# A change to a kernel

A Trainium2 kernel in raw Bass. Each change is traced through the code before it is run; then its result is given, and at the end why.

## The inputs

From the reference program:

~~~python
D_MODEL = 1024
BATCH = 1
SEQ = 512
DEPTH = 1
M_HEADS = 4
M_HEAD_DIM = 128
M_WIDTH = M_HEADS * M_HEAD_DIM
CONV_W = 4
CHUNK = 128
A_HEADS = 8
A_HEAD_DIM = 64
A_WIDTH = A_HEADS * A_HEAD_DIM
DIL_PATTERNS = ((128, 1), (512, 4), (2048, 16))
N_BUCKETS = 32
MAX_DISTANCE = 2048
MIX_WIDTH = M_WIDTH + A_WIDTH
IN_SIZES = (M_WIDTH, M_WIDTH, M_WIDTH, M_HEADS, M_HEADS, A_WIDTH, A_WIDTH, A_WIDTH)
IN_COLS = 3 * M_WIDTH + 2 * M_HEADS + 3 * A_WIDTH
PEER_HEADS = 8
N_KEYS = 128
N_EXPERTS = N_KEYS * N_KEYS
PEER_QDIM = 256
PEER_TOPK = 16
PEER_BLOCK = 128
EPS = 1e-6
DEPTH_2 = 2
CTX_LEN = 256
GRID_W = 64
N_MIXERS = 3
HEAD_DIM = 64
N_HEADS = D_MODEL // HEAD_DIM
N_KV_HEADS = max(1, N_HEADS // 4)
NA_WIN_H = 8
NA_WIN_W = 16
NA_QCOLS = 16
NA_KCOLS = NA_QCOLS + NA_WIN_W
SWA_RADIUS = 128
Q_BLOCK = 128
ROPE_THETA = 10000.0
D_FF = ((8 * D_MODEL // 3 + 127) // 128) * 128
CONV_W_2 = 3
RMS_EPS = 1e-6
NEG_INF = -1e30
N_LAYERS_NA = (DEPTH_2 + N_MIXERS - 1) // N_MIXERS
def setup_inputs(seed=0):
    out = dict(first_inputs(seed))
    for name, value in second_inputs(seed + 1).items():
        if name != "x":
            out[name + "_2"] = value
    return out
def setup_inputs(seed=0):
    import zlib
    import numpy as np
    out = dict(_drawn_inputs(seed))
    spreads = {}
    factors = {'norm1_g': 3.17,
     'conv_b': 4.444,
     'ig_b': 64.0,
     'mh_norm_g': 7.935,
     'skip_m': 8.0,
     'qn_g': 8.0,
     'kn_g': 8.0,
     'norm2_g': 8.0,
     'w_query': 4.022,
     'sub_keys1': 4.097,
     'sub_keys2': 4.085,
     'expert_u': 4.453,
     'expert_v': 4.028,
     'g_attn_2': 8.0,
     'g_ffn_2': 7.183,
     'na_g_q_2': 8.0,
     'na_g_k_2': 8.0,
     'na_rpb_2': 6.71,
     'swa_g_q_2': 8.0,
     'swa_g_k_2': 21.662,
     'swa_sink_2': 8.0,
     'ffn_conv_b_2': 7.74}
    for name, (base, spread) in spreads.items():
        noise = np.random.default_rng([zlib.crc32(name.encode()), seed]).standard_normal(out[name].shape)
        drawn = base * np.exp(spread * noise) if base else spread * noise
        out[name] = jnp.asarray(drawn.astype(out[name].dtype))
    for name, factor in factors.items():
        out[name] = (out[name] * factor).astype(out[name].dtype)
    return out
~~~

## The kernel

This version passes the check below. Parts that the changes do not touch are left out, as marked.

~~~python
import numpy as np
import concourse.bass as bass
from concourse import mybir
F32 = mybir.dt.float32
U32 = mybir.dt.uint32
FR = mybir.dt.float32r
ALU = mybir.AluOpType
ACT = mybir.ActivationFunctionType
AX_X = mybir.AxisListType.X
P = 128
BANK = 512
D = 1024
KD = D // P
SEQ = 512
CTX = 256
TOK = SEQ + CTX
TILES = SEQ // P
ALL_TILES = TOK // P
EPS = 1e-6
NEG = -1e30
RING = 4
M_HEADS = 4
CHUNKS = SEQ // P
UNITS = CHUNKS * M_HEADS
DIL_HEADS = 8
HEAD = 64
# ... lines 27 to 32 left out
KV_HEADS = 4
# ... lines 34 to 38 left out
FF_CHUNKS = D_FF // P
# ... lines 40 to 50 left out
    out, at = {}, 0
# ... lines 52 to 61 left out
BIG = H_HIGH + KD * TOK
H_LOW = 47064
FREE = BIG + 3 * KD * TOK
class Chain:
    def __init__(self, sem):
        self.sem, self.n = sem, 0
# ... lines 68 to 76 left out
        self.sem, self.base = sem, 0
    def at(self, n):
        return n + self.base
class Core:
    def __init__(self, nc):
# ... lines 82 to 87 left out
        self.weights_in = [Signal(nc.alloc_semaphore(f"weights_in{r}")) for r in range(RING)]
# ... lines 89 to 98 left out
        self.w_high, self.w_low, self.x_high, self.x_low = (self.shared(s) for s in ("w_high", "w_low", "x_high", "x_low"))
    def place(self, name, at, *shape, dtype=F32, rows=P):
        n = int(np.prod(shape))
        assert at + n <= SBUF_FLOATS, (name, at + n, SBUF_FLOATS)
        return self.nc.alloc_sbuf_tensor_at(name, [rows, *shape], dtype, offset=SBUF_START + 4 * at)
    def sem(self, name):
        return self.nc.alloc_semaphore(name)
    def shared(self, name):
        if name not in self.signals:
            self.signals[name] = Signal(self.nc.alloc_semaphore(name))
        return self.signals[name]
# ... lines 110 to 112 left out
        at, n = CONSTS[name]
# ... lines 114 to 129 left out
    def __init__(self, k, pieces, at=PICKS_AT, buffers=None, direct=1):
        k.names += 1
        self.k, self.nc, self.pieces, self.width, self.direct = k, k.nc, pieces, sum(n for _, n in pieces), direct
# ... lines 133 to 161 left out
    nc.tensor.matmul(bank, w_high, x_high, start=first, stop=False)
    nc.tensor.matmul(bank, w_high, x_low, start=False, stop=False)
    return nc.tensor.matmul(bank, w_low, x_high, start=False, stop=last)
class Ahead:
# ... lines 166 to 176 left out
        self.raw = [k.place(f"ahead_raw{k.names}_{r}", at, self.kp, P) for r, at in enumerate(raw_at)]
        self.high, self.low = ([k.place(f"ahead_{s}{k.names}_{r}", split_at[2 * i + r], self.kp, P, dtype=FR) for r in range(2)]
                               for i, s in enumerate(("high", "low")))
        self.loaded = [k.shared(f"ahead_in{r}") for r in range(self.n)]
        self.rounded, self.ready = k.shared("ahead_high"), k.shared("ahead_low")
        self.at = [s.base for s in self.loaded], self.rounded.base, self.ready.base
        for s, n in [(s, 16) for s in self.loaded] + [(s, self.n - self.first) for s in (self.rounded, self.ready)]:
            s.base += n
    def load(self, sp, split=0, last_runs=0):
        for r in list(range(self.first, self.n)) + list(range(self.first)):
            if self.left and self.left[r] is not None:
                sp.wait_ge(self.k.w_low.sem, split - self.left[r])
# ... lines 189 to 191 left out
            sp.dma_start(self.raw[r][:, :, :], source).then_inc(self.loaded[r].sem, 16)
    def round(self, act, r):
        act.wait_ge(self.loaded[r].sem, self.at[0][r] + 16)
        self.nc.scalar.activation(self.high[r][:, :, :], self.raw[r][:, :, :], ACT.Copy).then_inc(self.rounded.sem, 1)
    def subtract(self, pool, r):
# ... lines 197 to 201 left out
    def wait_exact(self, pe):
        pe.wait_ge(self.loaded[0].sem, self.at[0][0] + 16)
def product(k, block, w, n_chunks, k_chunks, pieces, high, low, at, epilogue, scalar=None, full=None, norm=None, parts=1,
# ... lines 205 to 209 left out
    raw = [k.place(f"w_raw{k.names}_{r}", at + r * kp * P, kp, P) for r in range(n_raw)]
# ... lines 211 to 214 left out
    w_high, w_low = (ahead.high, ahead.low) if ahead else (
# ... lines 216 to 219 left out
    width = sum(n for _, n in pieces)
# ... lines 221 to 226 left out
    def _(sp):
        if norm and norm.loads:
            norm.loads.x(sp)
        def load(it, r):
            sp.wait_ge(k.w_low.sem, k.w_low.at(it * RING + (r + 1)))
# ... lines 232 to 234 left out
            sp.dma_start(raw[r % n_raw][:, :, :], source).then_inc(k.weights_in[r % n_raw].sem, 16)
        if ahead:
            sp.wait_ge(k.w_low.sem, k.w_low.at(0))
        for r in range(done):
            sp.sem_inc(k.weights_in[r % n_raw].sem, 16)
        for r in range(done, RING):
            load(0, r)
            if r == 0:
                sp.wait_ge(k.weights_in[0].sem, k.weights_in[0].at(16))
# ... lines 244 to 258 left out
    def _(act):
# ... lines 260 to 263 left out
        def round_weights(it, r):
            act.wait_ge(k.weights_in[r % n_raw].sem, k.weights_in[r % n_raw].at(it * (16 * parts) + 16 * (r // n_raw + 1)))
            if not (isinstance(it, int) and it * RING + r < 2):
                act.wait_ge(k.product_done.sem, k.product_done.at((it * RING + (r - 1)) * n_pieces))
            nc.scalar.activation(w_high[r % 2][:, :, :], raw[r % n_raw][:, :, :], ACT.Copy).then_inc(k.w_high.sem, 1)
        if ahead:
            act.wait_ge(k.w_low.sem, k.w_low.at(0))
            act.sem_inc(k.w_high.sem, done)
        if norm:
            norm.squares(act)
            norm.factor(act)
            if not ahead:
                act.sem_inc(k.w_high.sem, 1)
# ... lines 277 to 280 left out
        elif full is not None:
            for c in range(k_chunks):
                nc.scalar.activation(high[:, c, 0:width], full[:, c, 0:width], ACT.Copy).then_inc(k.x_high.sem, 1)
# ... lines 284 to 325 left out
    def _(pool):
        def weights_low(it, r):
            pool.wait_ge(k.w_high.sem, k.w_high.at(it * RING + (r + 1)))
            nc.gpsimd.tensor_tensor(w_low[r % 2][:, :, :], raw[r % n_raw][:, :, :], w_high[r % 2][:, :, :].bitcast(F32), ALU.subtract
                                    ).then_inc(k.w_low.sem, 1)
# ... lines 331 to 338 left out
        pool.sem_inc(k.w_low.sem, n_raw + unsplit)
# ... lines 340 to 362 left out
    def _(pe):
        def chunk(it, r):
            pe.wait_ge(k.w_low.sem, k.w_low.at(it * RING + (n_raw + r + 1)))
# ... lines 366 to 376 left out
        def chunk_exact():
            if ahead:
                ahead.wait_exact(pe)
            else:
                pe.wait_ge(k.weights_in[0].sem, k.weights_in[0].at(16))
# ... lines 382 to 443 left out
class Modulation:
    def __init__(self, k, t, jobs, cond_at, at, small_at=None):
# ... lines 446 to 449 left out
        self.ring = [k.place(f"mod_w{k.names}_{r}", at + r * D, D) for r in range(MOD_RING)]
# ... lines 451 to 454 left out
    def block(self, i, it, r):
        first, step, _ = self.jobs[i]
        return it * (RING * step) + (first + r * step)
    def load(self, sp, it, r):
        n = len(self.jobs)
        for i in range(n):
            j = r * n + i
            sp.wait_ge(self.used.sem, self.used.at(it * (RING * n) + (j + 1)))
            sp.dma_start(self.ring[j % MOD_RING][:, :], self.w[self.block(i, it, r)]).then_inc(self.w_in[j % MOD_RING].sem, 16)
    def load_cond(self, act):
        act.dma_start(self.cond[:, :, :], self.c.rearrange("p (c d) -> p c d", d=D)).then_inc(self.cond_in.sem, 16)
# ... lines 466 to 474 left out
        for i, (_, _, conds) in enumerate(self.jobs):
# ... lines 476 to 500 left out
class Norm:
# ... lines 502 to 505 left out
        self.width = sum(n for _, n in pieces)
# ... lines 507 to 525 left out
    def scalar(self, act):
        k, nc = self.k, self.nc
        if self.shift is not None:
            for c in range(KD):
                act.wait_ge(self.h_ready.sem, self.h_ready.at(c + 1))
                for i, (t0, n) in enumerate(self.pieces):
# ... lines 532 to 534 left out
        for c in range(KD):
            act.wait_ge(self.exact_ready.sem, self.exact_ready.at(c + 1))
            nc.scalar.activation(k.h_high[:, c, 0:self.width], self.h[:, c, 0:self.width], ACT.Copy).then_inc(k.x_high.sem, 1)
    def wait_exact(self, pe, c):
        pe.wait_ge(self.exact_ready.sem, self.exact_ready.at(c + 1))
    def tensor(self, pe):
# ... lines 541 to 544 left out
        for c in range(0, KD, 2):
            pe.wait_ge(self.pair_ready.sem, self.pair_ready.at(c // 2 + 1))
            for i, (t0, n) in enumerate(self.pieces):
                mm = self.nc.tensor.matmul(k.psum[:, i, 0:n], k.const("ones"), self.sq[:, c, t0:t0 + n], start=(c == 0), stop=(c == KD - 2))
        mm.then_inc(self.sum_ready.sem, 1)
    def vector(self, dve):
# ... lines 551 to 562 left out
        for i, (t0, n) in enumerate(pieces[0:1] if self.v_context is not None else pieces):
            ins = nc.vector.tensor_scalar(self.v[:, t0:t0 + n], k.psum[:, i, 0:n], 1.0 / D, EPS, ALU.mult, ALU.add)
# ... lines 565 to 567 left out
        def scaled(c):
            for i, (t0, n) in enumerate(pieces):
# ... lines 570 to 573 left out
        for c in range(KD):
            dve.wait_ge(k.x_high.sem, k.x_high.at(c + 1))
            nc.vector.tensor_tensor(k.h_low[:, c, 0:w], self.h[:, c, 0:w], k.h_high[:, c, 0:w].bitcast(F32), ALU.subtract).then_inc(k.x_low.sem, 1)
    def count(self):
        if self.loads:
            for s, n in [(self.sq_ready, KD), (self.pair_ready, KD // 2)] + [(s, 16) for s in self.loads.x_in]:
                s.base += n
        if self.shift is not None:
# ... lines 582 to 588 stand in the diff
    raw = [k.place(f"rows_w{k.names}_{r}", at + r * step, step) for r in range(RING)]
    high, low = ([k.place(f"rows_{s}{k.names}_{r}", at + (RING * i + r) * step, step, dtype=FR) for r in range(RING)]
                 for i, s in ((1, "high"), (2, "low")))
    taken = k.shared("rows_taken")
    steps = [(b, c) for b in range(n_blocks) for c in range(KD)]
    with nc.Block() as block:
        @block.sync
        def _(sp):
# ... lines 597 to 603 stand in the diff
                x.sync_last(sp)
        @block.gpsimd
        def _(pool):
            for x in beside:
                x.gpsimd(pool)
# ... lines 609 to 615 stand in the diff
            for s in range(RING - 1):
                round_rows(s)
            for s, (b, c) in enumerate(steps):
                if s + RING - 1 < len(steps):
                    round_rows(s + RING - 1)
                if c == KD - 1:
                    for i in range(tiles):
                        act.wait_ge(k.product_done.sem, k.product_done.at(s * tiles + i + 1))
                        for place, n0, n in out(b, i):
                            ins = nc.scalar.activation(place, k.psum[:, (b * tiles + i) % n_banks, n0:n0 + n], ACT.Copy)
                        ins.then_inc(taken.sem, 1)
                for x in beside:
# ... lines 628 to 637 stand in the diff
        def _(pe):
            for s, (b, c) in enumerate(steps):
                pe.wait_ge(k.w_low.sem, k.w_low.at(s + 1))
                for i in range(tiles):
                    job = b * tiles + i
                    if c == 0 and job >= n_banks:
                        pe.wait_ge(taken.sem, taken.at(job - n_banks + 1))
                    t = slice(i * P, (i + 1) * P)
                    split_product(nc, k.psum[:, job % n_banks, 0:width], k.h_high[:, c, t], k.h_low[:, c, t], high[s % RING][:, 0:width], low[s % RING][:, 0:width],
                                  c == 0, c == KD - 1).then_inc(k.product_done.sem, 1)
# ... lines 648 to 654 stand in the diff
    taken.base += n_blocks * tiles
    for x in beside:
        x.count()
class First:
    def __init__(self, k):
        self.pT = k.place("projT", BIG, 16, SEQ)
        self.v_aug = k.place("v_aug", 24576, UNITS, P + 1)
        self.va = k.place("va", 26640, CHUNKS, BANK)
# ... lines 663 to 667 left out
FIRST_ROWS_AT, FIRST_WIDTH = 28800, (2 * BANK + 2 * M_HEADS) // 3
DIL_TAB_AT = 41896
class Cell:
    def __init__(self, k, t, f):
        self.k, self.nc, self.t, self.f = k, k.nc, t, f
        at = PICKS_AT
# ... lines 674 to 714 left out
    def sync_last(self, sp):
        pass
    def gpsimd(self, pool):
        pass
    def scalar(self, act, s):
        nc, f = self.nc, self.f
        if s - 1 in self.QK:
# ... lines 722 to 724 left out
            if i % 2 == 0:
                nc.scalar.activation(self.q_of(h), self.k.psum[:, 5, :], ACT.Copy).then_inc(self.qk_taken, 1)
            else:
                nc.scalar.activation(self.kT[:, 2 * h:2 * h + 2, :], self.k.psum[:, 5, :].rearrange("p (a b) -> p a b", b=CTX), ACT.Copy, scale=M_SCALE).then_inc(self.qk_taken, 1)
# ... lines 729 to 743 left out
        if s == 21:
            act.wait_ge(self.rows_turned, 1)
            nc.scalar.activation(self.cols[:, 0:3, :].rearrange("p a u -> p (a u)"), self.turned[:, 0:3 * UNITS], ACT.Exp)
            nc.scalar.activation(self.cols[:, 3, :], self.turned[:, 3 * UNITS:4 * UNITS], ACT.Copy).then_inc(self.cols_ready, 1)
# ... lines 748 to 788 left out
    def vector(self, dve, s):
# ... lines 790 to 815 left out
        if s == 10:
            dve.wait_ge(self.soft_ready, 1)
            nc.vector.tensor_tensor(self.lf[:, :], self.lf[:, :], self.soft[:, :], ALU.subtract).then_inc(self.lf_ready, 1)
# ... lines 819 to 825 left out
        if s == 16:
# ... lines 827 to 834 left out
            nc.vector.tensor_tensor(self.decay_line[:, :], self.m_line[:, 0:UNITS], self.t_line[:, :], ALU.subtract).then_inc(self.line_ready, 1)
        if s == 19:
# ... lines 837 to 843 left out
            nc.vector.tensor_tensor(self.leastT[:, :], self.lowT[:, :], self.bT[:, :], ALU.subtract).then_inc(self.rows_ready, 1)
# ... lines 845 to 855 left out
def stage_mlstm(k, f, cell):
# ... lines 857 to 861 left out
    at = FIRST_ROWS_AT + 3 * RING * FIRST_WIDTH + M_HEADS * SEQ
    sT = k.place("m_sT", at, UNITS, P)
    square = k.place("m_square", at + UNITS * P, UNITS, P)
    den, mean, y, work = (k.place("m_" + x, at + 2 * UNITS * P + i * UNITS, UNITS) for i, x in enumerate(("den", "mean", "y", "work")))
    (carried, first_state, states_ready, spread, weighted, scored, products_ready, num_summed, num_taken, squared, mean_ready, y_ready, h_ready, h_turned) = (
        k.sem("m_" + s) for s in ("carried", "first_state", "states_ready", "spread", "weighted", "scored", "products_ready", "num_summed", "num_taken",
# ... lines 868 to 877 left out
    with nc.Block() as block:
        @block.tensor
        def _(pe):
            def keys(n):
# ... lines 882 to 888 left out
                mm.then_inc(spread, 1)
# ... lines 890 to 922 left out
        def _(act):
            def weigh(n):
                act.wait_ge(spread, n + 1)
# ... lines 926 to 935 left out
            def root(g):
                c = slice(groups[g][0] * M_HEADS, groups[g][1] * M_HEADS)
                act.wait_ge(mean_ready, g + 1)
                k.act(act, nc.scalar.activation(y[:, c], mean[:, c], ACT.Ln))
                nc.scalar.activation(y[:, c], y[:, c], ACT.Exp, scale=-0.5).then_inc(y_ready, 1)
            act.wait_ge(carried, 1)
            nc.scalar.activation(state[:, 0, 0:3, :], ps[:, 0, 0:3 * W1].rearrange("p (h d) -> p h d", d=W1), ACT.Copy)
            nc.scalar.activation(state[:, 0, 3, :], carry(3), ACT.Copy).then_inc(first_state, 1)
# ... lines 944 to 953 left out
        def _(dve):
# ... lines 955 to 967 left out
            def mean_of(g):
# ... lines 969 to 977 left out
                nc.vector.tensor_scalar(mean[:, c], mean[:, c], 1.0 / P, EPS, ALU.mult, ALU.add).then_inc(mean_ready, 1)
# ... lines 979 to 1020 left out
HEADS_AT_ONCE = 32
GROUP = 4
class HeadNorm:
# ... lines 1024 to 1026 left out
        self.width = max(sum(n for _, n in pieces) for _, pieces, _ in jobs)
# ... lines 1028 to 1035 left out
        self.squared_act, self.squared_dve, self.summed, self.mean_ready, self.y_ready, self.y_done, self.y_out, self.scaled = (
            k.shared("head_norm_" + s) for s in ("squared", "y_split", "summed", "v_ready", "y_ready", "y_rounded", "spread_loaded", "scaled"))
        self.spread_in = [k.shared(f"chunk_in{i}") for i in range(n_slots)]
    def squared(self, j):
        x, pieces, _ = self.jobs[j]
# ... lines 1041 to 1044 left out
    def sync(self, sp, s):
        if s == self.out_at:
            sp.wait_ge(self.y_done.sem, self.y_done.at(1))
            sp.dma_start(self.rows.ap(), self.y[:, :]).then_inc(self.y_out.sem, 16)
        if s == self.out_at + 1:
            sp.wait_ge(self.y_out.sem, self.y_out.at(16))
# ... lines 1051 to 1054 left out
        self.read = max(0, s - self.out_at) * self.per_read
# ... lines 1056 to 1058 left out
    def spread(self, sp, j):
        if j >= self.n_slots:
            sp.wait_ge(self.scaled.sem, self.scaled.at(j - self.n_slots + 1))
        w = sum(n for _, n in self.jobs[j][1])
        for half in range(2):
            row = HEADS_AT_ONCE * (j % GROUP) + 2 * (j // GROUP) + half
            sp.dma_start(self.slots[j % self.n_slots][half * HEAD:(half + 1) * HEAD, 0:w], bass.AP(self.rows, row * self.width, [[0, HEAD], [1, w]])
                         ).then_inc(self.spread_in[j % self.n_slots].sem, 16)
# ... lines 1067 to 1127 left out
class DilatedTable:
    LENGTH = SEQ + P
    def __init__(self, k, t, tab, at):
# ... lines 1131 to 1135 left out
        self.tables_in, self.rel_ready, self.line_summed, self.line_ready, self.line_out, self.skew_out, self.skew_in = (k.shared("table_" + s).sem for s in (
# ... lines 1137 to 1186 left out
        self.tiles = self.n_keys // P
def stage_attention(k, name, pairs, scores_at, turned_at, stat_at, then, then_at, sink=None, table=None, then_after=0):
# ... lines 1189 to 1205 left out
    with nc.Block() as block:
# ... lines 1207 to 1310 left out
        def _(act):
# ... lines 1312 to 1316 left out
            def copy(w, half):
# ... lines 1318 to 1320 left out
                nc.scalar.activation(pT[:, buf_T(w, half), 0:pairs[w].n_keys], turned_tiles[:, 0:pairs[w].n_keys], ACT.Copy).then_inc(copied.sem, 1)
            def store(w):
                if pairs[w].stores:
                    act.wait_ge(summed.sem, summed.at(2 * w + 2))
                for to, source in pairs[w].stores:
                    nc.scalar.activation(to, source, ACT.Copy).then_inc(stored.sem, 1)
# ... lines 1327 to 1376 left out
def first_block(k, t, upto=99):
# ... lines 1378 to 1382 left out
    width = FIRST_WIDTH
    def parts(b, i):
        at = 0
        for place, n in ((f.gates[:, i, :], 2 * M_HEADS), *((f.v_aug[:, i * M_HEADS + h, 0:P], P) for h in range(M_HEADS)), (f.va[:, i, :], BANK)):
# ... lines 1387 to 1401 left out
    with k.nc.Block() as block:
        high, low = k.place("mix_high", BIG, KD, SEQ, dtype=FR), k.place("mix_low", BIG + KD * SEQ, KD, SEQ, dtype=FR)
# ... lines 1404 to 1432 left out
class Values:
    def __init__(self, k, t, f):
        self.k, self.nc, self.f = k, k.nc, f
        at = BIG
# ... lines 1437 to 1468 left out
    def round_v(self, act, r):
        self.nc.scalar.activation(self.v_high[r % 4][:, :], self.v_raw[r % 4][:, :], ACT.Copy).then_inc(self.v_high_ready, 1)
    def subtract_v(self, pool, r):
        self.nc.gpsimd.tensor_tensor(self.v_low[r % 4][:, :], self.v_raw[r % 4][:, :], self.v_high[r % 4][:, :].bitcast(F32), ALU.subtract).then_inc(self.v_split, 1)
def stage_pick(k, t, f, early, values):
# ... lines 1474 to 1476 left out
    at = BIG
# ... lines 1478 to 1496 left out
    at = max(at, BIG + 2 * N_KEYS * GATE_TOK)
# ... lines 1498 to 1528 left out
    with nc.Block() as block:
# ... lines 1530 to 1600 left out
        def _(pe):
# ... lines 1602 to 1608 left out
            def spread(it, g):
                pe.wait_ge(hot_ready, it * per_tile + (g + 1))
                pe.wait_ge(taken, it * per_tile + (g + 1))
                for j in range(group):
                    mm = nc.tensor.matmul(k.psum[:, g % 4, j * P:(j + 1) * P], hot1[g % 2][:, j, :], hot2[g % 2][:, j, :], start=True, stop=True)
                mm.then_inc(summed, 1)
# ... lines 1615 to 1652 left out
        def _(act):
            def round_u(c0, r):
# ... lines 1655 to 1657 left out
                nc.scalar.activation(u_high[r % 2][:, :, :], u_raw[r % 2][:, :, :], ACT.Copy).then_inc(u_high_ready, 1)
# ... lines 1659 to 1666 left out
            def take_gates(it, g):
# ... lines 1668 to 1672 left out
                nc.scalar.activation(o, k.psum[:, g % 4, :].rearrange("p (t c) -> p t c", c=N_KEYS), ACT.Copy).then_inc(taken, 1)
# ... lines 1674 to 1702 left out
        def _(dve):
# ... lines 1704 to 1711 left out
            with dve.Fori(0, TILES) as it:
# ... lines 1713 to 1724 left out
                nc.vector.tensor_tensor(weight, top[:, :, :], top[:, :, 0:1].to_broadcast([P, PEER_HEADS, TOPK]), ALU.subtract).then_inc(shifted, 1)
# ... lines 1726 to 1777 left out
def stage_values(k, b, then):
# ... lines 1779 to 1785 left out
    def loaded(it, r):
# ... lines 1787 to 1790 left out
    with nc.Block() as block:
# ... lines 1792 to 1808 left out
        def _(act):
            def pair_of(it, q, more=True):
                for r in range(q * pair, (q + 1) * pair):
                    act.wait_ge(gated, it * 8 + (4 + r + 1))
                    nc.scalar.activation(a_high[r % 4][:, :], a_full[r % 4][:, :], ACT.Copy).then_inc(a_high_ready, 1)
                if more:
                    for r in range((q + 1) * pair, (q + 2) * pair):
                        act.wait_ge(b.v_in[r % 4], loaded(it, r))
# ... lines 1817 to 1830 left out
        def _(pool):
            def subtract(it, r):
# ... lines 1833 to 1860 left out
        def _(dve):
            dve.sem_inc(gated, 4)
            dve.sem_inc(x_added, KD)
            def prepare(it, q):
                for r in range(q * pair, (q + 1) * pair):
                    dve.wait_ge(b.p_in[r % 4], loaded(it, r))
                    dve.wait_ge(b.g_in[q % 2], g_loaded(it, q))
                    nc.vector.tensor_tensor(by_gate(a_full[r % 4]), by_gate(p_slot[r % 4]), g_pair[q % 2][:, :, r % pair, :], ALU.mult).then_inc(gated, 1)
                for r in range(q * pair, (q + 1) * pair):
                    dve.wait_ge(a_high_ready, it * 8 + (r + 1))
                    nc.vector.tensor_tensor(a_low[r % 4][:, :], a_full[r % 4][:, :], a_high[r % 4][:, :].bitcast(F32), ALU.subtract).then_inc(a_split, 1)
# ... lines 1872 to 1914 left out
class NaTable:
    GROUPS = ((0, 2), (2, 4), (4, 8), (8, NA_HEADS))
    PAIRS = ALL_TILES
    def __init__(self, k, t, tab):
        self.k, self.nc, self.rows, self.tab = k, k.nc, t["rpb_rows"], tab
        self.loaded = [k.sem(f"na_table_in{i}") for i in range(len(self.GROUPS))]
        self.cleared, self.masked = k.sem("na_table_cleared"), k.sem("na_heads_masked")
    def load(self, sp, g):
        for h in range(*self.GROUPS[g]):
            for half in range(2):
                row = bass.AP(self.rows.tensor, h * RPB_H * GRID_W * P + GRID_W - 1, [[P - 1, GRID_W], [GRID_W * P, RPB_H], [1, GRID_W]])
                sp.dma_start(self.tab[half * HEAD:(half + 1) * HEAD, h, half:half + RPB_H, :], row).then_inc(self.loaded[g], 16)
# ... lines 1927 to 1933 left out
    def mask(self, pool, h):
        window = self.k.const("window").unsqueeze(1).to_broadcast([P, RPB_H + 1, GRID_W])
        g = [h < end for _, end in self.GROUPS].index(True)
        pool.wait_ge(self.loaded[g], 32 * (self.GROUPS[g][1] - self.GROUPS[g][0]))
        self.nc.gpsimd.tensor_tensor(self.tab[:, h, :, :], window, self.tab[:, h, :, :], ALU.subtract).then_inc(self.masked, 1)
# ... lines 1939 to 1954 left out
    def beside(self, pool, w):
# ... lines 1956 to 1958 left out
    def count(self):
        pass
NA_O_AT, NA_O_SPLIT = BIG + KD * TOK, FREE
def na_layer(k, t, layer, ahead):
    b = Layer(k, layer)
    both = PIECES
    with k.nc.Block() as block:
        product(k, block, t["na_qk"], 2 * KD, KD, both, k.h_high, k.h_low, FREE,
                copy_to(k, lambda it, r, i: one(b.qk, it * RING + r, *both[i]), both), norm=modulated_norm(k, layer, "g_attn", 0, both, k.v_context[:, :]),
                side=Modulation(k, t, ((MODS, 1, 2), (MODS + 2 * KD, 1, 1)), 28672, 28672 + 2 * D, 38912),
                split_at=NA_QK_SPLIT, ahead=ahead)
    tab = k.place("na_tab", FREE, NA_HEADS, RPB_H + 1, GRID_W)
    table = NaTable(k, t, tab)
    rows_at = FREE + 2 * (RPB_H + 1) * GRID_W + 5 * TOK
    heads = HeadNorm(k, "na_norm", [(x[:, c, :], both, k.par(g)) for c in range(KD) for x, g in ((b.q, "na_gq"), (b.key, "na_gk"))], rows_at - 5 * TOK, rows_at - TOK, PICKS_AT, 4,
                     period=1, sum_after=0, mean_at=4, factor_at=5, out_at=10, per_read=3, scale_at=9, per_step=3, queries=k.par("na_gq"))
    stage_rows(k, t["na_v"], 2, BANK, ALL_TILES, lambda n, i: [(b.v[:, i, n * BANK:(n + 1) * BANK], 0, BANK)], rows_at, (table, heads), 6)
    pairs = []
    for g in range(NA_HEADS // 2):
        context = [(b.key[h, g, SEQ:TOK], CTX) for h in HALVES]
        for i in range(ALL_TILES):
# ... lines 1980 to 1985 left out
            elif i == ALL_TILES - 1:
# ... lines 1987 to 1991 left out
    ahead = Ahead(k, t["na_o"], KD, FREE + RING * D, NA_O_SPLIT)
    behind = FREE + NA_HEADS * (RPB_H + 1) * GRID_W
    stage_attention(k, "na", pairs, [H_HIGH + i * TOK for i in range(4)] + [behind, behind + TOK], H_HIGH + 4 * TOK, PICKS_AT, ahead, (34, 40), table=table,
                    then_after=3 * ALL_TILES)
    up_ahead = Ahead(k, t[f"ffn_up{layer}"], KD, H_LOW, FFN_SPLITS[layer], exact=True)
    with k.nc.Block() as block:
        high, low = split_of_q(k, "na", layer)
        product(k, block, t["na_o"], KD, KD, both, high, low, NA_O_AT, add_to_x(k, lambda c, i: mod_col(k, layer, 2, c, i), both), full=b.q, sums=Squares(k, both),
                side=Modulation(k, t, ((4 * KD, 1, 2), (MODS + 4 * KD, 1, 1)), NA_O_AT + RING * D, NA_O_AT + RING * D + 2 * D, FREE - 2 * D),
# ... lines 2001 to 2004 left out
SWA_SPLIT, SWA_O_SPLIT = FREE - 40, FREE + 10 * TOK
SWA_AT = SWA_SPLIT + RING * D
SWA_K_SPLIT = SWA_AT + RING * D
ROPE_AT = BIG + (KD + KV_HEADS) * TOK
SWA_WIDTH = KV_HEADS * HEAD
SWA_V_AT = SWA_SPLIT - ALL_TILES * SWA_WIDTH
class Rotary:
    def __init__(self, k, t, layer, b, ahead):
        self.k, self.nc, self.t, self.layer, self.b, self.ahead = k, k.nc, t, layer, b, ahead
        self.n_keys, self.n = KV_HEADS, KV_HEADS + KD
        self.raw = [k.place(f"swa_raw{r}", SWA_AT + r * D, KD, P) for r in range(RING)]
# ... lines 2016 to 2018 left out
        self.slots = [k.place(f"swa_slot{r}", slots_at + r * TOK, TOK) for r in range(GROUP)]
        self.y = k.place("swa_y", slots_at + GROUP * TOK, TOK)
        self.v, self.u = (k.place(f"swa_{x}", SWA_K_SPLIT + GROUP * SEQ + i * TOK, TOK) for i, x in enumerate("vu"))
        self.squares = [k.place(f"swa_squares{r}", SWA_K_SPLIT + r * SEQ, SEQ) for r in range(GROUP)]
        self.factors = [self.nc.dram_tensor(f"swa_factors{g}", (P, TOK), F32) for g in range(3)]
# ... lines 2024 to 2030 stand in the diff
        return PIECES if n < self.n_keys else LATENT
    def width(self, n):
        return TOK if n < self.n_keys else SEQ
    def place(self, n):
        return self.b.key[:, n, :] if n < self.n_keys else self.b.q[:, n - self.n_keys, :]
    def square_slot(self, n):
        return self.slots[n] if n < self.n_keys else self.squares[n % GROUP]
    def banks(self, n):
        if n < self.n_keys:
            return [self.k.psum[:, 2 * n + i, 0:m] for i, (_, m) in enumerate(PIECES)]
        return [self.k.psum[:, n % GROUP, :]]
    def sum_banks(self, g):
        return [self.k.psum[:, 4 + i, 0:m] for i, (_, m) in enumerate(PIECES)] if g == 0 else [self.k.psum[:, 5 + g, :]]
    def done(self, n):
        return self.k.product_done.at(n + 1)
    def swap(self, sp, n):
        sp.wait_ge(self.taken.sem, self.taken.at(n + 1))
        if n >= GROUP:
            sp.wait_ge(self.rotated.sem, self.rotated.at(n - GROUP + 1))
        half = HEAD // 2
        for to in range(0, P, half):
            source = to + half if to // half % 2 == 0 else to - half
            sp.dma_start(self.swapped[n % GROUP][to:to + half, :], self.place(n)[source:source + half, 0:SEQ]).then_inc(self.swap_in[n % GROUP].sem, 16)
    def factors_out(self, sp, g):
        sp.wait_ge(self.y_done.sem, self.y_done.at(g + 1))
        sp.dma_start(self.factors[g].ap(), self.y[:, :]).then_inc(self.y_out.sem, 16)
    def spread(self, sp, g):
        sp.wait_ge(self.y_out.sem, self.y_out.at(16 * (g + 1)))
        for j in range(GROUP):
            n = GROUP * g + j
            if g:
                sp.wait_ge(self.scaled.sem, self.scaled.at(n - GROUP + 1))
            for h in range(2):
                sp.dma_start(self.slots[j][h * HEAD:(h + 1) * HEAD, 0:self.width(n)], bass.AP(self.factors[g], (HEADS_AT_ONCE * j + h) * TOK, [[0, HEAD], [1, self.width(n)]])
                             ).then_inc(self.spread_in[j].sem, 16)
    def take(self, act, n):
# ... lines 2067 to 2071 left out
        for (t0, m), bank in zip(self.pieces(n), self.banks(n)):
            ins = nc.scalar.activation(self.square_slot(n)[:, t0:t0 + m], bank, ACT.Square)
        ins.then_inc(self.squared.sem, 1)
        for (t0, m), bank in zip(self.pieces(n), self.banks(n)):
            ins = nc.scalar.activation(self.place(n)[:, t0:t0 + m], bank, ACT.Copy, scale=gain)
        ins.then_inc(self.taken.sem, 1)
    def root(self, act, g):
        w = self.width(GROUP * g)
        act.wait_ge(self.mean_ready.sem, self.mean_ready.at(g + 1))
        self.k.act(act, self.nc.scalar.activation(self.y[:, 0:w], self.v[:, 0:w], ACT.Ln))
        self.nc.scalar.activation(self.y[:, 0:w], self.y[:, 0:w], ACT.Exp, scale=-0.5).then_inc(self.y_ready.sem, 1)
    def sum(self, pe, g):
        pe.wait_ge(self.squared.sem, self.squared.at(GROUP * (g + 1)))
        pe.wait_ge(self.taken.sem, self.taken.at(self.n_keys))
        heads = self.k.const("heads")[:, HEADS_AT_ONCE - 2:2 * HEADS_AT_ONCE - 2]
        for (t0, m), bank in zip(self.pieces(GROUP * g), self.sum_banks(g)):
            for j in range(GROUP):
                mm = self.nc.tensor.matmul(bank[HEADS_AT_ONCE * j:HEADS_AT_ONCE * (j + 1), :], heads, self.square_slot(GROUP * g + j)[:, t0:t0 + m], start=True, stop=True)
        mm.then_inc(self.summed.sem, 1)
    def mean(self, dve, g):
        dve.wait_ge(self.summed.sem, self.summed.at(g + 1))
        for (t0, m), bank in zip(self.pieces(GROUP * g), self.sum_banks(g)):
            ins = self.nc.vector.tensor_scalar(self.v[:, t0:t0 + m], bank, 1.0 / HEAD, EPS, ALU.mult, ALU.add)
        ins.then_inc(self.mean_ready.sem, 1)
    def refine(self, dve, g):
        w = self.width(GROUP * g)
        dve.wait_ge(self.y_ready.sem, self.y_ready.at(g + 1))
        newton(self.k, dve, self.y[:, 0:w], self.v[:, 0:w], self.u[:, 0:w])
        dve.sem_inc(self.y_done.sem, 1)
    def rotate(self, dve, n):
        nc, V = self.nc, self.k.dve
        x, other = self.place(n)[:, 0:SEQ], self.swapped[n % GROUP][:, :]
        if n == 0:
            dve.wait_ge(self.rope_in.sem, self.rope_in.at(16))
        dve.wait_ge(self.swap_in[n % GROUP].sem, self.swap_in[n % GROUP].at(64 * (n // GROUP + 1)))
        nc.vector.tensor_tensor(other, other, self.rope[:, 1, :], ALU.mult)
        V(dve, nc.vector.tensor_tensor(x, x, self.rope[:, 0, :], ALU.mult))
        nc.vector.tensor_tensor(x, x, other, ALU.add).then_inc(self.rotated.sem, 1)
# ... lines 2110 to 2115 left out
    def products(self):
        k, nc, ahead, n_all = self.k, self.nc, self.ahead, self.n
        norm = modulated_norm(k, self.layer, "g_attn", 0, PIECES)
        w_high, w_low = ahead.high, ahead.low
        loads = lambda n: k.weights_in[n % RING].at(16 * len(range(2 + (n - 2) % RING, n + 1, RING)))
        with nc.Block() as block:
            @block.sync
            def _(sp):
                def load(n):
                    if n >= 2 + RING:
                        sp.wait_ge(k.w_low.sem, k.w_low.at(n - RING + 1))
                    source = self.t["swa_k"][n] if n < self.n_keys else self.t["swa_q"][n - self.n_keys]
                    sp.dma_start(self.raw[n % RING][:, :, :], source.rearrange("p (k n) -> p k n", n=P)).then_inc(k.weights_in[n % RING].sem, 16)
                for n in range(2, 2 + RING):
                    load(n)
                sp.dma_start(self.rope[:, :, :], self.t["rope"]).then_inc(self.rope_in.sem, 16)
                for n in range(4):
                    load(n + 6)
                    self.swap(sp, n)
                for n in range(4, 6):
                    load(n + 6)
                    self.swap(sp, n)
                self.swap(sp, 6)
# ... lines 2139 to 2149 stand in the diff
                    act.wait_ge(k.weights_in[n % RING].sem, loads(n))
                    act.wait_ge(k.product_done.sem, self.done(n - 2))
                    nc.scalar.activation(w_high[n % 2][:, :, :], self.raw[n % RING][:, :, :], ACT.Copy).then_inc(k.w_high.sem, 1)
                act.sem_inc(k.w_high.sem, 2)
                norm.factor(act)
                norm.scalar(act)
                for n in range(n_all):
# ... lines 2157 to 2159 left out
                    if n == 5:
                        self.root(act, 0)
                    if n == 9:
                        self.root(act, 1)
            @block.gpsimd
            def _(pool):
                ahead.wait(pool)
                pool.sem_inc(k.w_low.sem, 2)
                for n in range(2, n_all):
                    pool.wait_ge(k.w_high.sem, k.w_high.at(n + 1))
                    nc.gpsimd.tensor_tensor(w_low[n % 2][:, :, :], self.raw[n % RING][:, :, :], w_high[n % 2][:, :, :].bitcast(F32), ALU.subtract).then_inc(k.w_low.sem, 1)
            @block.tensor
            def _(pe):
                ahead.wait_exact(pe)
                for bank, (t0, m) in zip(self.banks(0), PIECES):
                    for c in range(KD):
                        norm.wait_exact(pe, c)
                        mm = nc.tensor.matmul(bank, ahead.raw[0][:, c, :], norm.h[:, c, t0:t0 + m], start=(c == 0), stop=(c == KD - 1))
                mm.then_inc(k.product_done.sem, 1)
                for n in range(1, n_all):
                    pe.wait_ge(k.w_low.sem, k.w_low.at(n + 1))
# ... lines 2181 to 2183 left out
                    for bank, (t0, m) in zip(self.banks(n), self.pieces(n)):
                        for c in range(KD):
                            pe.wait_ge(k.x_low.sem, k.x_low.at(c + 1))
                            mm = split_product(nc, bank, w_high[n % 2][:, c, :], w_low[n % 2][:, c, :], k.h_high[:, c, t0:t0 + m], k.h_low[:, c, t0:t0 + m],
                                               c == 0, c == KD - 1)
                    mm.then_inc(k.product_done.sem, 1)
                    if n == 4:
                        self.sum(pe, 0)
                    if n == 8:
                        self.sum(pe, 1)
            @block.vector
            def _(dve):
                negate_scale(k, dve, k.par("swa_gq"))
                norm.vector(dve)
                for n in range(4):
                    self.rotate(dve, n)
                self.mean(dve, 0)
                self.rotate(dve, 4)
                self.refine(dve, 0)
                self.rotate(dve, 5)
                self.rotate(dve, 6)
                for n in range(4):
                    self.scale(dve, n)
                self.rotate(dve, 7)
                self.mean(dve, 1)
                self.rotate(dve, 8)
                self.refine(dve, 1)
                self.rotate(dve, 9)
        for r in range(RING):
            k.weights_in[r].base += 16 * len(range(2 + (r - 2) % RING, n_all, RING))
        k.product_done.base += n_all
        k.w_high.base += n_all
        k.w_low.base += n_all
        k.x_high.base += KD
# ... lines 2218 to 2231 stand in the diff
        if s == 0:
            self.sum(pe, 2)
# ... lines 2234 to 2249 stand in the diff
            for n in range(8, 12):
                self.scale(dve, n)
    def count(self):
        for s, n in ((self.taken, self.n), (self.squared, self.n), (self.summed, 3), (self.mean_ready, 3), (self.y_ready, 3), (self.y_done, 3), (self.y_out, 48),
                     (self.scaled, self.n), (self.rotated, self.n), (self.rope_in, 16)):
            s.base += n
        for s in self.swap_in:
            s.base += 64 * self.n // GROUP
        for s in self.spread_in:
            s.base += 32 * self.n // GROUP
def swa_layer(k, t, layer, ahead):
    b = Layer(k, layer)
    both = PIECES
# ... lines 2263 to 2269 stand in the diff
        for qc in range(per):
            for i in range(TILES):
                lo, hi = max(0, i - 1), min(TILES, i + 2)
                m = (hi - lo) * P
                y = (lo - (i - 1)) * P
# ... lines 2275 to 2281 left out
    stage_attention(k, "swa", pairs, [FREE + i * TOK for i in range(6)], FREE + 6 * TOK, PICKS_AT, ahead, (24, 28), sink=k.par("sink", 0, NA_HEADS))
    up_ahead = Ahead(k, t[f"ffn_up{layer}"], KD, H_LOW, FFN_SPLITS[layer], exact=True)
    with k.nc.Block() as block:
        high, low = split_of_q(k, "swa", layer)
        product(k, block, t["swa_o"], KD, KD, LATENT, high, low, NA_O_AT, add_to_x(k, lambda c, i: mod_col(k, layer, 2, c, i), LATENT), full=b.q,
                side=Modulation(k, t, ((MODS + 5 * KD, 1, 1),), NA_O_AT + RING * D, NA_O_AT + RING * D + 2 * D, FREE - 2 * D),
                sums=Squares(k, LATENT), split_at=SWA_O_SPLIT, ahead=ahead, then=up_ahead)
    return up_ahead
FFN_RAW = (H_LOW - 2 * RING * D, BIG + (FF_CHUNKS + 4) * SEQ)
FFN_SPLITS = tuple(at + RING * D for at in FFN_RAW)
DOWN_SIZE = D_FF // 2
DOWN_SPLIT = H_LOW - 4 * DOWN_SIZE
HOLE_CHUNK = 4
# ... lines 2295 to 2304 left out
def conv_ffn(k, t, layer, pieces, ahead):
    nc = k.nc
    width = sum(n for _, n in pieces)
    act_T = k.place(f"ffn_act{layer}", BIG, FF_CHUNKS, width)
    at = BIG + FF_CHUNKS * width
    conv = k.place(f"ffn_conv{layer}", at, 2, 2, width)
    conv_done, silu_done = k.shared("ffn_conv_done"), k.shared("ffn_silu_done")
# ... lines 2312 to 2336 left out
    if last:
        down_ahead = Ahead(k, t[name], FF_CHUNKS, FFN_SPLITS[layer] + RING * D, DOWN_SPLIT, 2)
# ... lines 2339 to 2345 left out
    low = k.place(f"ffn_low{layer}", BIG, FF_CHUNKS, width, dtype=FR)
    if last:
        high, next_ahead, sums = k.place(f"ffn_high{layer}", FFN_RAW[layer], FF_CHUNKS, width, dtype=FR), None, None
    else:
        high = Split(k.place("ffn_high_first", at, HOLE_CHUNK, width, dtype=FR), HOLE_CHUNK,
# ... lines 2351 to 2378 left out
def constants():
# ... lines 2380 to 2397 left out
    spread = np.arange(HEADS_AT_ONCE)[:, None, None] == 2 * np.arange(HEADS_AT_ONCE // 2)[None, :, None] + p.T[None] // HEAD
# ... lines 2399 to 2422 left out
    at = 3 * mw + 2 * M_HEADS
# ... lines 2424 to 2469 left out
~~~

## The check

Each version is built for the chip and then run in the instruction-level simulator with its race detector on. The run must end, and the outputs must be finite and agree with the reference within bounds. A version can fail by a data race, a semaphore race, a deadlock, NaN or inf, wrong values, a read of memory that it has not written, or a refusal by the build. The simulator fills memory that was never written with NaN and refuses most reads of bytes that still belong to an earlier tile.

## Change 1, to the kernel above

~~~diff
--- before.py
+++ after.py
@@ -582,7 +582,9 @@
             self.exact_ready.base += KD
         for s, n in ((self.sum_ready, 1), (self.v_ready, 1), (self.y_ready, 1), (self.h_ready, KD)):
             s.base += n
-def stage_rows(k, w, n_blocks, width, tiles, out, at, beside=(), n_banks=8, step=BANK):
+LOW_LEAD = 2
+def stage_rows(k, w, n_blocks, width, tiles, out, at, beside=(), n_banks=8, step=BANK, loaded=None):
+    n_loaded, lead = (RING, LOW_LEAD) if loaded else (0, 0)
     nc = k.nc
     k.names += 1
     assert width <= step
@@ -597,7 +599,8 @@
             for s, (b, c) in enumerate(steps):
                 if s >= RING:
                     sp.wait_ge(k.w_low.sem, k.w_low.at(s - RING + 1))
-                sp.dma_start(raw[s % RING][:, 0:width], w[b][:, c * width:(c + 1) * width]).then_inc(k.weights_in[s % RING].sem, 16)
+                if s >= n_loaded:
+                    sp.dma_start(raw[s % RING][:, 0:width], w[b][:, c * width:(c + 1) * width]).then_inc(k.weights_in[s % RING].sem, 16)
                 for x in beside:
                     x.sync(sp, s)
             for x in beside:
@@ -609,7 +612,10 @@
         @block.scalar
         def _(act):
             def round_rows(s):
-                act.wait_ge(k.weights_in[s % RING].sem, k.weights_in[s % RING].at(16 * (s // RING + 1)))
+                if s < n_loaded:
+                    act.wait_ge(loaded.sem, loaded.at(16))
+                else:
+                    act.wait_ge(k.weights_in[s % RING].sem, k.weights_in[s % RING].at(16 * ((s - n_loaded) // RING + 1)))
                 if s >= RING:
                     act.wait_ge(k.product_done.sem, k.product_done.at((s - RING + 1) * tiles))
                 nc.scalar.activation(high[s % RING][:, 0:width], raw[s % RING][:, 0:width], ACT.Copy).then_inc(k.w_high.sem, 1)
@@ -628,10 +634,15 @@
                     x.scalar(act, s)
         @block.vector
         def _(dve):
-            for s, (b, c) in enumerate(steps):
+            def subtract_rows(s):
                 dve.wait_ge(k.w_high.sem, k.w_high.at(s + 1))
                 nc.vector.tensor_tensor(low[s % RING][:, 0:width], raw[s % RING][:, 0:width], high[s % RING][:, 0:width].bitcast(F32), ALU.subtract
                                         ).then_inc(k.w_low.sem, 1)
+            for s in range(lead):
+                subtract_rows(s)
+            for s, (b, c) in enumerate(steps):
+                if s + lead < len(steps):
+                    subtract_rows(s + lead)
                 for x in beside:
                     x.vector(dve, s)
         @block.tensor
@@ -648,7 +659,9 @@
                 for x in beside:
                     x.tensor(pe, s)
     for r in range(RING):
-        k.weights_in[r].base += 16 * len(range(r, len(steps), RING))
+        k.weights_in[r].base += 16 * len(range(r + n_loaded, len(steps), RING))
+    if loaded:
+        loaded.base += 16
     k.product_done.base += len(steps) * tiles
     k.w_high.base += len(steps)
     k.w_low.base += len(steps)
@@ -2024,7 +2037,8 @@
         self.taken = k.bank_read
         self.squared, self.summed, self.mean_ready, self.y_ready, self.y_done, self.y_out, self.scaled, self.rotated = (
             k.shared("head_norm_" + s) for s in ("squared", "summed", "v_ready", "y_ready", "y_rounded", "spread_loaded", "scaled", "y_split"))
-        self.rope_in = k.shared("table_in")
+        self.rope_in, self.rows_in = k.shared("table_in"), k.shared("rows_ahead_in")
+        self.rows_raw = k.place("swa_rows_ahead", SWA_AT, D)
         self.swap_in = [k.shared(f"chunk_in{r}") for r in range(GROUP)]
         self.spread_in = [k.shared(f"chunk_in{GROUP + r}") for r in range(GROUP)]
     def pieces(self, n):
@@ -2139,11 +2153,12 @@
                 self.factors_out(sp, 0)
                 self.swap(sp, 7)
                 self.spread(sp, 0)
-                for n in range(8, 10):
-                    self.swap(sp, n)
+                self.swap(sp, 8)
+                sp.wait_ge(k.w_low.sem, k.w_low.at(2 * RING + 1))
+                sp.dma_start(self.rows_raw[:, :], self.t["swa_v"][0][:, 0:D]).then_inc(self.rows_in.sem, 16)
+                self.swap(sp, 9)
+                self.swap(sp, 10)
                 self.factors_out(sp, 1)
-                self.swap(sp, 10)
-                self.spread(sp, 1)
             @block.scalar
             def _(act):
                 def round_weights(n):
@@ -2218,14 +2233,16 @@
         k.x_low.base += KD
         norm.count()
     def sync(self, sp, s):
-        if s == 3:
-            self.swap(sp, self.n - 1)
+        if s == RING - 1:
+            self.spread(sp, 1)
     def sync_last(self, sp):
         self.factors_out(sp, 2)
         self.spread(sp, 2)
     def gpsimd(self, pool):
         pass
     def scalar(self, act, s):
+        if s == 0:
+            self.swap(act, self.n - 1)
         if s == 1:
             self.root(act, 2)
     def tensor(self, pe, s):
@@ -2234,16 +2251,16 @@
     def vector(self, dve, s):
         if s == 0:
             self.rotate(dve, 10)
+        if s == 1:
+            self.mean(dve, 2)
         if s == 2:
-            self.mean(dve, 2)
+            self.refine(dve, 2)
         if s == 3:
+            self.rotate(dve, 11)
+        if s == 4:
             self.scale(dve, 4)
             self.scale(dve, 5)
-        if s == 4:
-            self.refine(dve, 2)
         if s == 5:
-            self.rotate(dve, 11)
-        if s == 6:
             self.scale(dve, 6)
             self.scale(dve, 7)
         if s == KD - 1:
@@ -2263,7 +2280,7 @@
     v = k.place("swa_v_rows", SWA_V_AT, ALL_TILES, SWA_WIDTH)
     rotary = Rotary(k, t, layer, b, ahead)
     rotary.products()
-    stage_rows(k, t["swa_v"], 1, SWA_WIDTH, ALL_TILES, lambda n, i: [(v[:, i, :], 0, SWA_WIDTH)], FREE, (rotary,), 6)
+    stage_rows(k, t["swa_v"], 1, SWA_WIDTH, ALL_TILES, lambda n, i: [(v[:, i, :], 0, SWA_WIDTH)], SWA_AT, (rotary,), 6, SWA_WIDTH, rotary.rows_in)
     per = 2
     pairs = []
     for g in range(KV_HEADS):
~~~

### Trace

1. Hunks in order.
 - `stage_rows` signature: adds `loaded`, giving `n_loaded, lead` = 4, 2 or 0, 0.
 - `sync`: no weight DMA for `s < n_loaded`.
 - `scalar`: `round_rows` waits on `loaded` for the first four steps, and the `weights_in` counts shift.
 - `vector`: subtraction runs `lead` steps ahead.
 - Tail: the bases of `weights_in` and `loaded` change.
 - `Rotary.__init__`: `rows_in` and `rows_raw` at `SWA_AT`, 1024 floats.
 - `products` sync: a DMA into `rows_raw` after `w_low` 9; `factors_out(1)` moves after `swap(10)`; `spread(1)` goes away.
 - `sync`/`scalar` beside: `spread(sp, 1)` at s = 3; `swap(act, 11)` at s = 0.
 - `vector` beside: mean, refine, rotate and scale move to other steps.
 - `swa_layer`: `at` becomes `SWA_AT`, step 256, `loaded` = `rows_in`.

2. Other callers. With `loaded=None`, `n_loaded` = `lead` = 0: every DMA is issued, the wait is `16 * (s // RING + 1)`, `subtract_rows(s)` runs in the old place, and the base uses `range(r, ...)`. These calls are unchanged.

3. Layout. `raw[r]` sits at `SWA_AT + 256r`, so four slots fill exactly the 1024 floats of `rows_raw`. The source `swa_v[0][:, 0:D]` holds columns c*256 for c = 0..3, which are what steps 0..3 want in `raw[0..3]`. `high` takes `SWA_AT`+1024 to +2048 and `low` +2048 to +3072, below `SWA_K_SPLIT` = `SWA_AT`+4096, where `squares`, `v` and `u` lie. The region is the `swa_raw` ring of `products`, whose last readers run before the new block. `swapped`, `rope` and the slots have addresses in omitted lines; they are in use during `products` beside that ring. `assert width <= step` is 256 <= 256.

4. Does the early DMA overwrite a weight still being read? `rows_raw` covers `swa_raw0`, used by n = 4 and n = 8 only, since n stops at 11. `pool.sem_inc(k.w_low.sem, 2)` followed by one increment per n from 2 puts n = 8 at 2 + 7 = 9. The queue waits `k.w_low.at(2 * RING + 1)` = 9. That subtract itself waited `w_high` 9, after the scalar read of the same slot. Both readers are finished at 9, and the DMA loading n = 8 was waited for before that.

5. Can the new wait stall `products`? `w_low` 9 needs round 8, which needs `product_done` for n = 6 and the load of n = 8, issued in the second sync loop. None of that depends on `swap(9)`, `swap(10)` or `factors_out(1)`. The vector queue goes: rotate 7 (`swap(7)`, ahead), mean 1, rotate 8 (`swap(8)`, ahead), refine 1, rotate 9 (`swap(9)`, needing taken 10 and rotated 6). `swap(10)` needs taken 11 and rotated 7. Taken 11 comes after `root(1)` on scalar, which needs mean 1, which stands after rotate 7 and needs sum 1. `factors_out(1)` needs `y_done` 2, from refine 1. No cycle appears; the exact interleave of takes is in omitted lines.

6. Counts in `stage_rows`. Steps 0..3 wait `loaded.at(16)`, a single DMA. Steps 4..7 wait `16 * ((s - 4) // 4 + 1)` = 16 on their own slot, and each slot gets one DMA; the base adds `16 * len(range(r + 4, 8, 4))` = 16. These match, and `products` has already advanced its own `weights_in` base.

7. Slot reuse with the lead. Vector iteration s performs subtract s+2 into `low[(s+2)%4]`, last read by PE step s-2. It waits `w_high` s+3, posted by round s+2, which for s+2 >= 4 waits `product_done.at((s - 1) * 6)`, that is steps 0..s-2. For s = 2, subtract 4 has step 0 complete; for s = 5, subtract 7 has steps 0..3 complete. The raw DMA for step 4 waits `w_low` 1, which follows both reads of `raw[0]`.

8. Suspicion: removing `spread(1)` from `products` removes the wait on `y_out` 32 in that block. `factors_out(1)` now ends the sync queue there, with its read of `self.y` possibly in flight, and `root(act, 2)` writes `self.y` at s = 1 of the next block. `root` waits only `mean_ready` 3. Mean 2 waits `summed` 3, from `sum(2)`, which waits `squared` and `taken`; nothing on that branch mentions `y_out`. The Trainium skill's DMA page says only the completion semaphore tells that the transfer is done, so the block's end is not relied on. Is there another path?

9. Scalar at s = 1 first calls `round_rows(1 + 3)`, step 4. That waits `k.weights_in[0]` at 16 for the DMA of step 4. Sync issues that DMA at s = 4, after `x.sync(sp, 3)`, whose `spread` begins `sp.wait_ge(self.y_out.sem, self.y_out.at(16 * (g + 1)))` = 32. Sync waits in order, so the step 4 data cannot arrive before `y` was read out. `x.scalar(act, 1)` stands after `round_rows(4)` in the same loop trip. The write of `y` is therefore ordered by `weights_in[0]`; `refine(2)` follows `root(2)`.

10. Does that path make a cycle? `spread(1)` needs scaled 1..4, posted by `scale(0..3)` in `products`, and `y_out` 32. Sync s = 4 then needs `w_low` 1, an early vector subtract. Round 4 also needs `product_done` 6, PE step 0, which needs `w_low` 1. Vector s = 1: subtract 3 needs round 3, made at scalar s = 0 with only `loaded` to wait for; mean 2 needs `sum(2)` after PE step 0. Scalar s = 1 `root(2)` then has mean 2. Vector s = 2: subtract 4 needs round 4, which precedes `root(2)`; refine 2 then needs `y_ready` 3. All run forward.

11. `swap(act, 11)` at s = 0: `wait_ge` taken 12 and rotated 8, both posted in `products`. It writes `swapped[3]`, last read by rotate 7, which rotated 8 covers. Four DMAs bring `swap_in[3]` from 128 to 192; rotate 11 at vector s = 3 waits 64 * 3 = 192. Earlier increments were consumed by rotates 3 and 7, so no partial count mixes. A plain DMA from the scalar queue is hardware-generated per the Trainium skill's DMA page, so the operand form is legal.

12. `scale(4)` and `scale(5)` at s = 4 come after `spread(1)` at sync s = 3; scale 6 and 7 at s = 5 post scaled 8. `sync_last` does `factors_out(2)` with `y_done` 3 from vector s = 2, then `spread(2)` needing scaled 5..8. Vector s = 7 scales 8..11 after that, and rotate 11 at s = 3 precedes `scale(11)`. Sync's last weight waits need only `w_low` 4. The scaled order stays 4, 5, 6, 7, 8..11. Lines of `scale` are omitted, but the calls keep their ascending order.

13. `mean(2)` now runs at s = 1, writing `v`. Earlier readers of `v` are `root(1)` and refine 1, both before: `root(1)` posted `y_ready` 2, which refine 1 waited for on this queue. PSUM bank 7 for `sum(2)` is disjoint from row banks 0..5, so mean reads no bank that PE is writing.

14. Weighing. No fault was found. The riskiest access is `root(2)` overwriting `y` under `factors_out(1)`; it is closed by the `weights_in` wait in `round_rows(4)` behind `spread(1)`'s `y_out` wait. Next is the preload over `swa_raw0`, closed by `w_low` 9. The residue is in omitted addresses. The version is expected to pass.

Verdict before the run: it passes the check (chance of passing: 85 in 100).

### Result

The version read memory that it had not written, or went out of bounds.

~~~text
RuntimeError: Attempt to read data for sbuf tensor rows_w30_0_17062 (id: 358) accessed memory that's potentially conflicting with
  - swa_rows_ahead_16128 (line 103, 
~~~

## Trying a fix

The message, cut after "line 103,", refuses a read of `rows_w30_0` because its bytes may belong to `swa_rows_ahead`. Line 103 is the allocation in `place`, so it names no culprit. `Rotary.products` fills `rows_raw`, the tile `swa_rows_ahead`, at `SWA_AT`. `stage_rows` then places `raw[0..3]` at `SWA_AT + 256r`, and the `if s >= n_loaded` line skips their first DMAs. `round_rows(0)` waits for `loaded` and reads `raw[0]`, a tile never written; equal addresses do not hand it the earlier tile's data. Slots 1 to 3, and the reads in `subtract_rows`, have the same slip. The repair must name the preloaded data through the tile that received it. Cutting `raw` from `rows_raw` mends both engines' reads and later refills at one place, and keeps the preload.

~~~diff
--- before.py
+++ after.py
@@ -584,10 +584,11 @@
             s.base += n
 LOW_LEAD = 2
-def stage_rows(k, w, n_blocks, width, tiles, out, at, beside=(), n_banks=8, step=BANK, loaded=None):
+def stage_rows(k, w, n_blocks, width, tiles, out, at, beside=(), n_banks=8, step=BANK, loaded=None, rows=None):
     n_loaded, lead = (RING, LOW_LEAD) if loaded else (0, 0)
     nc = k.nc
     k.names += 1
     assert width <= step
-    raw = [k.place(f"rows_w{k.names}_{r}", at + r * step, step) for r in range(RING)]
+    raw = ([rows[:, r * step:(r + 1) * step] for r in range(RING)] if loaded else
+           [k.place(f"rows_w{k.names}_{r}", at + r * step, step) for r in range(RING)])
     high, low = ([k.place(f"rows_{s}{k.names}_{r}", at + (RING * i + r) * step, step, dtype=FR) for r in range(RING)]
                  for i, s in ((1, "high"), (2, "low")))
@@ -2281,5 +2282,5 @@
     rotary = Rotary(k, t, layer, b, ahead)
     rotary.products()
-    stage_rows(k, t["swa_v"], 1, SWA_WIDTH, ALL_TILES, lambda n, i: [(v[:, i, :], 0, SWA_WIDTH)], SWA_AT, (rotary,), 6, SWA_WIDTH, rotary.rows_in)
+    stage_rows(k, t["swa_v"], 1, SWA_WIDTH, ALL_TILES, lambda n, i: [(v[:, i, :], 0, SWA_WIDTH)], SWA_AT, (rotary,), 6, SWA_WIDTH, rotary.rows_in, rotary.rows_raw)
     per = 2
     pairs = []
~~~

All eight steps now read, and the last four refill, the tile that the early DMA wrote, so no second tile claims those bytes. Addresses, space and semaphore counts stay as they were. A slice of a slice is already used in `swap`. Remaining risk lies in a later fault that this early stop hid: the moved `swap(act, 11)`, `spread(1)` or `root(2)`, whose printed waits appear to order them, and omitted addresses. Passing is the likelier outcome. Chance of passing: 85 in 100.

The patched version passed the check.

The run confirms that reads through `rows_raw` pass the check; it was not made on a chip. The patch only quiets the check: addresses, transfers, waits and counts are as before, and no overlap or part of the change is given up. "Equal addresses do not hand it the earlier tile's data" holds for the check alone, since the bytes are the same. "No second tile claims those bytes" overlooks `swa_raw0`, also at `SWA_AT`, whose readers finish earlier.

## Why change 1 failed

The deciding rule is the check's own: it refuses most reads of bytes that still belong to an earlier tile, whatever their address. Before the change, every step's DMA wrote the `rows_w` slot that the step then read, so owner and reader agreed. For this read only the checker objects: addresses and columns agree, and `loaded.at(16)` waits for the full count, after which the Trainium skill's DMA page says all data has landed.

The trace in hindsight. Step 3 went wrong. It computed that "four slots fill exactly the 1024 floats of `rows_raw`" and took equal addresses and columns as enough. It never asked under which tensor the bytes were written and under which they were read. The two separate `k.place` calls and the check's rule on earlier tiles were both printed, so the failure could be told before any run.

Step 6 then counted the semaphores of that same read correctly, which settles order but not ownership. Step 14 ranked `y` and the preload over `swa_raw0` as the riskiest accesses and left this one out.

The other counts recheck: `w_low` 9 for n = 8 and 192 for `swap_in[3]`. The `y_out` path of step 9 holds too, and it stays in the patched version, where `round_rows(4)` still waits on `weights_in[0]` for the DMA issued behind `spread(1)`.

To carry over. When a change moves a load into an earlier stage and drops the load in the consumer, check that the consumer reads through the very tensor the load wrote. Under this check, most reads of a second tensor placed at the same address, for what was written through the first, are refused; it has to be written itself before such a read.
